# Adaptive-norm recurrent mixer, product-key expert layer, attention and gated feed-forward

A Trainium2 kernel in Tile, and a series of changes to it. Each change is traced through the code, then its result is given.

`first` computes the modulation rows and a convolution and recurrent mixer, `peer` applies a product-key expert layer, and `second` applies attention and a gated feed-forward. Many matrix products go through `proj`, which loads a weight block, splits it into high and low parts, lets `mm3` issue three TensorE matmuls per contraction tile into one PSUM tile, and hands that tile to a callback. The generator `ada_rest` is stepped in the callbacks of projections: each step loads one weight row set and scales it into `acc` on VectorE, and `ada_sum` reduces `acc` over partitions by matmuls against ones. In `peer`, 384 tokens go through all 128 expert blocks, while the last 128 tokens use gathered rows. Tiles come from pools with a fixed number of slots per tag, and semaphores are generated from the program order of reads and writes; the `after` edges only pace the schedule.

## The inputs

The reference program's inputs, by name, type and shape:

~~~text
x: float32 [1, 512, 1024]
c: float32 [1, 1024]
w_ada: float32 [1, 1024, 6144]
b_ada: float32 [1, 6144]
norm1_g: float32 [1, 1024]
w_in: float32 [1, 1024, 2560]
conv_a_w: float32 [1, 3, 512]
conv_b_w: float32 [1, 4, 512]
conv_b_b: float32 [1, 512]
w_r: float32 [1, 8, 64, 64]
b_r: float32 [1, 8, 64]
w_i: float32 [1, 8, 64, 64]
b_i: float32 [1, 8, 64]
lru_lambda: float32 [1, 8, 64]
gn_a: float32 [1, 512]
gn_b: float32 [1, 512]
w_out: float32 [1, 1024, 1024]
norm2_g: float32 [1, 1024]
w_q: float32 [1, 1024, 1024]
sub_keys: float32 [1, 8, 2, 128, 64]
expert_u: float32 [1, 16384, 1024]
expert_v: float32 [1, 16384, 1024]
final_g: float32 [1024]
positions_2: int32 [1, 512]
norm_mix_g_2: float32 [1, 1024]
w_in_2: float32 [1, 1024, 4008]
b_forget_2: float32 [1, 8]
q_a_norm_g_2: float32 [1, 256]
w_q_up_2: float32 [1, 256, 768]
kv_a_norm_g_2: float32 [1, 128]
w_kv_up_2: float32 [1, 128, 1024]
w_branch_a_2: float32 [1, 512, 1024]
w_branch_b_2: float32 [1, 512, 1024]
b_gate_2: float32 [1, 2048]
w_out_2: float32 [1, 1024, 1024]
norm_ffn_g_2: float32 [1, 1024]
w_ffn_gate_2: float32 [1, 1024, 2816]
w_ffn_up_2: float32 [1, 1024, 2816]
w_ffn_down_2: float32 [1, 2816, 1024]
norm_final_g_2: float32 [1024]
~~~

## The kernel

This version passes the check below. Parts that the changes do not touch are left out, as marked.

~~~python
from contextlib import ExitStack
import numpy as np
import concourse.bass as bass
import concourse.tile as tile
from concourse import mybir
F32 = mybir.dt.float32
F32R = mybir.dt.float32r
F16 = mybir.dt.float16
I32 = mybir.dt.int32
U32 = mybir.dt.uint32
AF = mybir.ActivationFunctionType
ALU = mybir.AluOpType
AX = mybir.AxisListType
PSUM = bass.MemoryType.PSUM
DRAM = bass.MemoryType.DRAM
P = 128
T = 512
D = 1024
KT = D // P
TD = 384
RING = 22
SP = 66
U_EVERY = 3.5
G_EVERY = 4
W_ACT = 1.0
W_BOTH = 4.3
W_V = 1.9
LAST = 3
NE = 128
TB = 16
NTB = TD // TB
W_IN = (0, 1, 4, 5, 2, 3, 6, 7, 8, 9)
HEADS = {7: (0, 4, 5, 6, 7), 16: (1, 2), 19: (3,)}
GATE_A = (1, 4, 5, 7)
GATE_B = (1, 3, 5, 6)
ADA_IN = {2: (2, 2), 3: (2, 2), 6: (2, 1), 7: (2, 1), 8: (2, 0)}
EPS = 1e-6
NEG = -3.0e38
FF = 2816
FT = FF // P
ROWS = [16 // (a + 1) for a in range(16)]
STARTS = [sum(ROWS[:a]) for a in range(16)]
NCAND = sum(ROWS)
VECS = [("c", 8), ("b_ada", 48), ("norm1", 8), ("norm2", 8), ("final", 8), ("tap_a", 12), ("tap_b", 16),
# ... lines 45 to 47 left out
VOFF = {}
# ... lines 49 to 52 left out
NV = _o
class K:
    def __init__(self, tc, a, ctx):
        self.tc, self.nc, self.a, self.ctx = tc, tc.nc, a, ctx
    def pool(self, name, bufs=1, space=None, ctx=None, side=None):
        kw = {} if space is None else {"space": space}
        if side:
            kw["side"] = side
        if space is not DRAM:
            kw["reuse_waits"] = "tile"
        return (ctx or self.ctx).enter_context(self.tc.tile_pool(name=name, bufs=bufs, **kw))
    def v(self, name, i=0, n=1):
        o, w = VOFF[name]
        return self.vec[:, o + i:o + i + n]
    def after(self, ins, before):
        self.tc.add_manual_dep(ins.ins, before.ins.name, mybir.DependencyInfo(
            mybir.DependencyClass.NoSync, mybir.DependencyReason.SCHED_ONLY), reason="pace")
    def split(self, hi, lo, src, eng=None):
        self.nc.scalar.activation(hi, src, AF.Copy)
        (eng or self.nc.vector).tensor_tensor(lo, src, hi.bitcast(F32), op=ALU.subtract)
    def wload(self, src, cols):
        raw = self.rawp.tile([P, 2048], F32, name="raw")
        self.nc.sync.dma_start(raw[:, :cols], src)
        return raw
    def wsplit(self, raw, pool=None, name=None, bufs=2, eng=None):
        cols = raw.shape[1]
        if pool is None:
            hi = self.whp.tile([P, 1024], F32R, name="whi")
            lo = self.wlp.tile([P, 1024], F32R, name="wlo")
        else:
            hi, lo = [pool.tile([P, cols], F32R, name=name + x, bufs=bufs) for x in "hl"]
        self.split(hi[:, :cols], lo[:, :cols], raw, eng)
        return hi, lo
    def mm3(self, out, trip, start=True, stop=True):
        nc = self.nc
        n = len(trip)
        first = None
        for i, (wh, wl, xh, xl) in enumerate(trip):
            ins = nc.tensor.matmul(out, wh, xh, start=start and i == 0, stop=False)
            first = first or ins
            nc.tensor.matmul(out, wh, xl, start=False, stop=False)
            nc.tensor.matmul(out, wl, xh, start=False, stop=stop and i == n - 1)
        return first
    def proj(self, blocks, kt, xh, xl, fn, psp, nb=256, m=P, tag="mm", ntok=T, behind=(), pre=None, eng=None, order=None, last=0):
        n = 0
        order = order or range(kt)
        xh, xl = [x if isinstance(x, list) else [x[:, k] for k in range(kt)] for x in (xh, xl)]
        for i, src in enumerate(blocks):
            raw = pre if i == 0 and pre is not None else self.wload(src, kt * nb)
            g = max(1, 1024 // nb)
            ws = []
            for k0 in range(0, kt, g):
                kn = min(g, kt - k0)
                h, l = self.wsplit(raw[:, k0 * nb:(k0 + kn) * nb], eng=eng)
                ws += [(h[:, i * nb:(i + 1) * nb], l[:, i * nb:(i + 1) * nb]) for i in range(kn)]
            pss = [None] * (nb // m)
            n0 = n
            def part(j, ks):
                s = slice(j * m, (j + 1) * m)
                if ks[0] == order[0]:
                    pss[j] = psp(n0 + j) if callable(psp) else psp.tile([P, T], F32, name="mm", tag=tag)
                first = self.mm3(pss[j][:m, :ntok],
                                 [(ws[k][0][:, s], ws[k][1][:, s], xh[k][:, :ntok], xl[k][:, :ntok]) for k in ks],
                                 start=ks[0] == order[0], stop=ks[-1] == order[-1])
                if ks[0] == order[0] and n0 + j < len(behind):
                    self.after(first, behind[n0 + j])
            cut = kt - last if last and i == 0 else 0
            if cut:
                for j in range(nb // m):
                    part(j, order[:cut])
            for j in range(nb // m):
                part(j, order[cut:])
                fn(n, pss[j])
                n += 1
    def stat(self, st, sq, first, last, tts=range(T // P)):
        nc = self.nc
        for tt in tts:
            ins = nc.tensor.matmul(st[:, tt:tt + 1], sq[:, tt * P:(tt + 1) * P], self.ones[:, :1],
                             start=first and tt == 0, stop=last and tt == tts[-1], skip_group_check=True)
        return ins
    def sumsq(self, st, n, src, acc, sq, eng=None):
        nc = self.nc
        sq = acc if n == 0 else sq
        nc.scalar.activation(sq, src, AF.Square)
        if 0 < n < KT - 1:
            (eng or nc.vector).tensor_tensor(acc, acc, sq, op=ALU.add)
        if n >= KT - 2:
            self.stat(st, acc if n < KT - 1 else sq, n == KT - 2, n == KT - 1)
    def rstd(self, out, st, n):
        nc = self.nc
        nc.vector.tensor_scalar(out, st, 1.0 / n, EPS, op0=ALU.mult, op1=ALU.add)
        nc.vector.reciprocal(out, out)
        nc.scalar.activation(out, out, AF.Sqrt)
    def bcast(self, out, tok, tts=range(T // P)):
        for tt in tts:
            ins = self.nc.tensor.transpose(out[:, tt * P:(tt + 1) * P], tok[:, tt:tt + 1].to_broadcast([P, P]),
                                           self.ident)
        return ins
    def build(self):
# ... lines 152 to 157 left out
        self.vec = cp.tile([P, NV], F32, name="vec")
        nc.sync.dma_start(self.vec, a["vec"])
        self.ones = cp.tile([P, P], F32, name="ones")
        nc.vector.memset(self.ones, 1.0)
        jp = cp.tile([P, P], I32, name="jp")
        nc.gpsimd.iota(jp, pattern=[[1, P]], base=0, channel_multiplier=-1)
        self.ident = cp.tile([P, P], F32, name="ident")
        nc.vector.tensor_scalar(self.ident, jp, 0.0, None, op0=ALU.is_equal)
        self.ada = cp.tile([P, 6, KT], F32, name="ada")
        self.A1 = cp.tile([P, KT], F32, name="A1")
        self.A2 = cp.tile([P, KT], F32, name="A2")
        dp = self.pool("x1d", 1, DRAM)
        self.x1d = dp.tile([P, KT, T], F32, name="x1d")
        self.csd = dp.tile([P, T], F32, name="csd")
        self.resd = dp.tile([P, KT, T], F32, name="resd")
        self.hh = hp.tile([P, KT, T], F32R, name="hh")
        self.hl = hp.tile([P, KT, T], F32R, name="hl")
        self.rt = cp.tile([P, 3, 4], F32, name="rt")
        self.fm = cp.tile([P, KT], F32, name="fm")
        nc.vector.tensor_tensor(self.fm, self.v("final", 0, 8), self.v("nmix", 0, 8), op=ALU.mult)
        self.h2g = cp.tile([P, D], F32, name="h2g")
# ... lines 179 to 181 left out
    def log1p(self, out, e, s, s2, acc):
        nc = self.nc
        nc.vector.tensor_scalar(acc, e, 2.0, None, op0=ALU.add)
        nc.vector.reciprocal(acc, acc)
        nc.vector.tensor_tensor(s, e, acc, op=ALU.mult)
        nc.vector.tensor_tensor(s2, s, s, op=ALU.mult)
        nc.vector.tensor_scalar(acc, s2, 2.0 / 17, 2.0 / 15, op0=ALU.mult, op1=ALU.add)
        for n in (13, 11, 9, 7, 5, 3, 1):
            nc.vector.tensor_tensor(acc, acc, s2, op=ALU.mult)
            nc.vector.tensor_scalar(acc, acc, 2.0 / n, None, op0=ALU.add)
        nc.vector.tensor_tensor(out, acc, s, op=ALU.mult)
    def first(self):
        nc, tc, a = self.nc, self.tc, self.a
        with ExitStack() as ctx:
            sp = self.pool("f1", 1, ctx=ctx)
            wk = self.pool("f2", 2, ctx=ctx)
            xres = self.pool("x0", 1, None, ctx, "right").tile([P, KT, T], F32, name="xres")
            psp = self.pool("fps", 3, PSUM, ctx)
            pst = self.pool("fst", 1, PSUM, ctx)
            psr = self.pool("fpr", 2, PSUM, ctx)
            hh, hl = self.hh, self.hl
            y = sp.tile([P, 8, T], F32, name="y")
            rg = sp.tile([P, 4, T], F32, name="rg")
            ig = sp.tile([P, 4, T], F32, name="ig")
            th = sp.tile([P, 4, T], F32, name="th")
            def ada_row(acc, s, k):
                sc = cact[:, k:k + 1]
                if k:
                    self.row = nc.vector.scalar_tensor_tensor(acc, s, sc, acc, op0=ALU.mult, op1=ALU.add)
                else:
                    nc.vector.tensor_scalar(acc, s, sc, None, op0=ALU.mult)
            def ada_part(part, bufs):
                acc = wk.tile([P, D], F32, name="acc", bufs=1) if part else \
                    rg[:, :2].rearrange("p a t -> p (a t)")
                for q in range(4):
                    raw = bufs[q] if q < len(bufs) else self.rawp.tile([P, 4, T], F32, name="raw")
                    raw = raw.rearrange("p a t -> p (a t)")
                    nc.sync.dma_start(raw.rearrange("p (k n) -> p k n", k=2), a["w_ada"][part, :, 2 * q:2 * q + 2])
                    for k in range(2):
                        ada_row(acc, raw[:, k * D:(k + 1) * D], 2 * q + k)
                return lambda: ada_sum(part, acc)
            def ada_rest():
                bufs = [x[:, 2 * i:2 * i + 2].rearrange("p a t -> p (a t)") for x in (th, rg) for i in range(2)]
                for n, part in enumerate((2, 4, 3, 5)):
                    i = 2 * (n % 2)
                    acc = ig[:, i:i + 2].rearrange("p a t -> p (a t)")
                    for k in range(KT):
                        nc.gpsimd.dma_start(bufs[k % 4], a["w_ada"][part, :, k])
                        ada_row(acc, bufs[k % 4], k)
                        if k == KT - 1:
                            ada_sum(part, acc)
                        yield
            def ada_sum(part, acc):
                ps = pst.tile([P, KT], F32, name="adp")
                for j0, j1 in ((0, 2), (2, KT)) if part == 0 else ((0, KT),):
                    for j in range(j0, j1):
                        nc.tensor.matmul(ps[:, j:j + 1], acc[:, j * P:(j + 1) * P], self.ones[:, :1],
                                         start=True, stop=True)
                    ins = nc.vector.tensor_tensor(self.ada[:, part, j0:j1], ps[:, j0:j1],
                                                  self.v("b_ada", part * 8 + j0, j1 - j0), op=ALU.add)
                    self.row = self.row if j0 else ins
            cact = sp.tile([P, KT], F32, name="cact")
            nc.scalar.activation(cact, self.v("c", 0, 8), AF.Silu)
            for k in range(0, KT, 4):
                nc.sync.dma_start(xres[:, k:k + 4], a["xT"][:, k:k + 4])
            ada_part(1, [y[:, :4], y[:, 4:], rg, ig])()
            nc.vector.scalar_tensor_tensor(self.A1, self.ada[:, 1], 1.0, self.v("norm1", 0, 8),
                                           op0=ALU.add, op1=ALU.mult)
            st = pst.tile([P, 4], F32, name="st")
            sacc = sp.tile([P, T], F32, name="sacc")
            for k in range(KT):
                self.sumsq(st, k, xres[:, k], sacc, wk.tile([P, T], F32, name="sq"), nc.gpsimd)
            rt = sp.tile([P, 4], F32, name="rt")
            self.rstd(rt, st, D)
            R1 = psr.tile([P, T], F32, name="R", tag="R")
# ... lines 257 to 270 left out
            pre = self.rawp.tile([P, 2048], F32, name="raw")
            first = nc.sync.dma_start(pre, a["w_in"][W_IN[0]])
            nl = sp.tile([P, 8, 4], F32, name="nl")
# ... lines 274 to 284 left out
            wrh = sp.tile([P, 8 * P], F32R, name="wrh")
            wrl = sp.tile([P, 8 * P], F32R, name="wrl")
            self.split(wrh, wrl, wri, nc.gpsimd)
            sel = sp.tile([P, 2], F32, name="sel")
# ... lines 289 to 292 left out
            def conv(out, xp, taps, n, bias=None):
                if bias is None:
                    nc.vector.tensor_scalar(out, xp[:, n - 1:n - 1 + T], taps[:, n - 1:n], None, op0=ALU.mult)
                else:
                    nc.vector.tensor_scalar(out, xp[:, n - 1:n - 1 + T], taps[:, n - 1:n], bias,
                                            op0=ALU.mult, op1=ALU.add)
                for k in range(n - 1):
                    nc.vector.scalar_tensor_tensor(out, xp[:, k:k + T], taps[:, k:k + 1], out,
                                                   op0=ALU.mult, op1=ALU.add)
            def zfn(n, ps):
                if n < 4:
                    xp = wk.tile([P, T + 3], F32, name="xp")
                    nc.vector.memset(xp[:, :3], 0.0)
                    nc.scalar.activation(xp[:, 3:], ps, AF.Copy)
                    xh = wk.tile([P, T], F32, name="xh")
                    conv(xh, xp, self.v("tap_b", 4 * n, 4), 4, self.v("conv_b", n))
                    xhh = wk.tile([P, T], F32R, name="xhh")
                    xhl = wk.tile([P, T], F32R, name="xhl")
                    self.split(xhh, xhl, xh)
                    for g, (dst, b) in enumerate(((rg, "b_r"), (ig, "b_i"))):
                        pr = psr.tile([P, T], F32, name="pr", tag="R")
                        w = slice((g * 4 + n) * P, (g * 4 + n + 1) * P)
                        self.mm3(pr, [(wrh[:, w], wrl[:, w], xhh, xhl)])
                        nc.scalar.activation(dst[:, n], pr, AF.Sigmoid, bias=self.v(b, n))
                    nc.vector.tensor_tensor(ig[:, n], ig[:, n], xh, op=ALU.mult)
                    if n == 3:
                        lru()
                elif n < 8:
                    ge = wk.tile([P, T], F32, name="ge")
                    nc.scalar.activation(ge, ps, AF.Gelu_apprx_tanh)
                    nc.vector.tensor_tensor(y[:, n], y[:, n], ge, op=ALU.mult)
                    if n in HEADS:
                        head_stats(HEADS[n])
                else:
                    c, w = divmod(n - 8, 3)
                    if w == 0:
                        gcs[c] = wk.tile([P, T], F32, name="gc")
                        nc.scalar.activation(gcs[c], ps, AF.Copy)
                    elif w == 1:
                        xp = wk.tile([P, T + 3], F32, name="xp")
                        nc.vector.memset(xp[:, :2], 0.0)
                        nc.vector.tensor_tensor(xp[:, 2:2 + T], gcs[c], ps, op=ALU.mult)
                        cv = wk.tile([P, T], F32, name="cv")
                        conv(cv, xp, self.v("tap_a", 3 * c, 3), 3)
                        gcs[c] = cv
                    else:
                        nc.vector.tensor_tensor(y[:, c], gcs[c], ps, op=ALU.mult)
                        if n in HEADS:
                            head_stats(HEADS[n])
            def lru():
# ... lines 343 to 346 left out
                for c in range(4):
                    a2 = wk.tile([P, T], F32, name="a2")
# ... lines 349 to 355 left out
            def head_stats(cs):
                n = len(cs)
                hs = pst.tile([P, n, 4, 2], F32, name="hs", tag="hs", bufs=1)
                for i, c in enumerate(cs):
                    sq = wk.tile([P, T], F32, name="sq")
                    nc.scalar.activation(sq, y[:, c], AF.Square)
                    for tt in range(4):
                        nc.tensor.matmul(hs[:, i, tt], sq[:, tt * P:(tt + 1) * P], sel, start=True, stop=True)
                r = wk.tile([P, n, 4, 2], F32, name="hr")
                self.rstd(r, hs, 64)
                for i, c in enumerate(cs):
                    rr = wk.tile([P, 4, 2, 64], F32, name="hrr")
                    nc.scalar.activation(rr, r[:, i, :, :, None].to_broadcast([P, 4, 2, 64]), AF.Copy)
                    R = psr.tile([P, T], F32, name="R", tag="R")
                    for tt in range(4):
                        nc.tensor.transpose(R[:, tt * P:(tt + 1) * P], rr[:, tt].rearrange("p h d -> p (h d)"),
                                            self.ident)
                    g = self.v("gn_a", c) if c < 4 else self.v("gn_b", c - 4)
                    nc.vector.scalar_tensor_tensor(y[:, c], y[:, c], g, R, op0=ALU.mult, op1=ALU.mult)
            rest = ada_rest()
            def ada_steps(n):
                for _ in range(n):
                    next(rest, None)
            for i in W_IN:
                def fn(n, ps):
                    zfn(2 * i + n, ps)
                    ada_steps(ADA_IN.get(i, (0, 0))[n])
                self.proj([a["w_in"][i]], KT, hh, hl, fn, psp, pre=pre if i == W_IN[0] else None,
                          eng=nc.gpsimd if i in W_IN[:2] else None)
            nc.vector.scalar_tensor_tensor(self.A2, self.ada[:, 4], 1.0, self.v("norm2", 0, 8),
                                           op0=ALU.add, op1=ALU.mult)
            for c in range(KT):
                self.split(hh[:, c], hl[:, c], y[:, c])
            st2 = pst.tile([P, 4], F32, name="st2", tag="st")
            def ofn(n, ps):
                nc.vector.scalar_tensor_tensor(xres[:, n], ps, self.ada[:, 2, n:n + 1], xres[:, n],
                                               op0=ALU.mult, op1=ALU.add)
                self.sumsq(st2, n, xres[:, n], sacc, wk.tile([P, T], F32, name="sq"))
                ada_steps(2)
            self.proj([a["w_out"][i] for i in range(4)], KT, hh, hl, ofn, psp,
                      order=(4, 5, 6, 7, 0, 1, 2, 3), last=1)
            nc.sync.dma_start(self.x1d, xres)
            rt2 = sp.tile([P, 4], F32, name="rt2")
            self.rstd(rt2, st2, D)
            R2 = psr.tile([P, T], F32, name="R", tag="R")
            self.bcast(R2, rt2)
            hg = th[:, :2].rearrange("p a (b t) -> p (a b) t", t=P)
            for k in range(KT):
                t = wk.tile([P, T], F32, name="t")
                nc.vector.scalar_tensor_tensor(t, xres[:, k], self.A2[:, k:k + 1], R2, op0=ALU.mult, op1=ALU.mult)
                b = self.ada[:, 3, k:k + 1]
                nc.scalar.activation(hh[:, k], t, AF.Identity, bias=b)
                nc.vector.scalar_tensor_tensor(hl[:, k], t, b, hh[:, k].bitcast(F32), op0=ALU.add, op1=ALU.subtract)
                if TD < T:
                    nc.vector.tensor_scalar(hg[:, k], t[:, TD:], b, None, op0=ALU.add)
                    if k % 4 == 3:
                        tp = psr.tile([P, T], F32, name="tp", tag="R")
                        for j in range(4):
                            nc.tensor.transpose(tp[:, j * P:(j + 1) * P], hg[:, k - 3 + j], self.ident)
                        nc.scalar.activation(self.h2g[:, (k - 3) * P:(k + 1) * P], tp, AF.Copy)
    def topk(self, tile_i, sc, tkp, consts, res):
        nc = self.nc
        stc, wtc, btc = consts
        s1 = tkp.tile([P, 16, 16], F32, name="s1")
        ix = tkp.tile([P, 16, 16], U32, name="ix")
# ... lines 421 to 435 left out
        cand = tkp.tile([P, 8, NCAND], F32, name="cand")
# ... lines 437 to 444 left out
        bv = tkp.tile([P, 8, 16], F32, name="bv")
        bp = tkp.tile([P, 8, 16], U32, name="bp")
# ... lines 447 to 458 left out
        e = tkp.tile([P, 16, 8], F32, name="e")
# ... lines 460 to 462 left out
        sm = tkp.tile([P, 8], F32, name="sm")
# ... lines 464 to 467 left out
        pos = tkp.tile([P, 16, 8], F16, name="pos")
        nc.vector.tensor_copy(pos, bp.rearrange("p h k -> p k h"))
        ij = tkp.tile([P, 2, 16, 8], F16, name="ij")
        nc.vector.tensor_copy(ij, ix.rearrange("p (h c) r -> p c r h", c=2))
        di = tkp.tile([P, 16, 8], F16, name="di")
# ... lines 473 to 476 left out
        ge = tkp.tile([P, 16, P], F16, name="ge")
        nc.vector.tensor_tensor(ge, pf[:, None, :].to_broadcast([P, 16, P]), stc, op=ALU.is_ge)
        m = tkp.tile([P, 16, P], F16, name="m")
        def tree(out):
            for n in (8, 4, 2):
                nc.vector.tensor_tensor(m[:, :n], m[:, :n], m[:, n:2 * n], op=ALU.add)
            nc.vector.tensor_tensor(out, m[:, 0], m[:, 1], op=ALU.add)
        def by_head(x):
            return x[:, :, None, :].to_broadcast([P, 16, 16, 8])
# ... lines 486 to 491 left out
        bb = tkp.tile([P, P], F16, name="bb")
# ... lines 493 to 500 left out
    def peer(self):
        nc, tc, a = self.nc, self.tc, self.a
        hh, hl = self.hh, self.hl
        NT = TD // P
        with ExitStack() as ctx:
            gd = self.pool("gdram", 1, DRAM, ctx)
            gdram = gd.tile([NTB, P, P, TB], F32, name="gdram")
# ... lines 508 to 513 left out
            def u_step(e, eng=None):
                if e % 2 == 0:
                    uraw[0] = self.wload(a["uT"][e // 2], 2048)
                z = (e % 2) * D
                hi, lo = (w.rearrange("p (k n) -> p k n", k=KT) for w in self.wsplit(uraw[0][:, z:z + D], eng=eng))
                ps = pact.tile([P, TD], F32, name="act")
                self.mm3(ps, [(hi[:, k], lo[:, k], hh[:, k, :TD], hl[:, k, :TD]) for k in range(KT)])
                if e < SP:
                    r = pers.tile([P, TD], F32, name="sp", bufs=2)
                    nc.scalar.activation(r, ps, AF.Gelu)
                    nc.sync.dma_start(actd[e], r)
                else:
                    r = rp.tile([P, TD], F32, name="ring", bufs=RING)
                    nc.scalar.activation(r, ps, AF.Gelu)
                    ring[e] = r
            def act(e):
                if e >= SP:
                    return ring.pop(e)
                r = pers.tile([P, TD], F32, name="sp", bufs=2)
                nc.sync.dma_start(r, actd[e])
                return r
            gres = {n: pers.tile([P, P], F32, name="gr" + n) for n in "ijg"}
            gidx = pers.tile([P, P], I32, name="gidx")
            dots = pers.tile([P, P], F32, name="dots")
            grp = self.pool("grow", 3, ctx=ctx)
            coef = [None]
            acc = [None]
            def behind(ins):
                if coef[0] is not None:
                    self.after(ins, coef[0])
            def gather(n, k):
                row = grp.tile([P, D], F32, name="row")
                nc.gpsimd.indirect_dma_start(out=row, out_offset=None, in_=a[n],
                                             in_offset=bass.IndirectOffsetOnAxis(ap=gidx[:, k:k + 1], axis=0))
                return row
            def gsteps():
                for k in range(P):
                    row = gather("eu", k)
                    behind(nc.vector.scalar_tensor_tensor(row, row, 1.0, self.h2g, op0=ALU.mult, op1=ALU.mult,
                                                          accum_out=dots[:, k:k + 1]))
                    yield
                nc.scalar.activation(dots, dots, AF.Gelu)
                nc.vector.tensor_tensor(dots, dots, gres["g"], op=ALU.mult)
                for k in range(P):
                    row = gather("ev", k)
                    if k == 0:
                        nc.vector.tensor_scalar(acc[0], row, dots[:, k:k + 1], None, op0=ALU.mult)
                    else:
                        behind(nc.vector.scalar_tensor_tensor(acc[0], row, dots[:, k:k + 1], acc[0], op0=ALU.mult,
# ... lines 563 to 565 left out
            actd = gd.tile([max(SP, 1), P, TD], F32, name="actd")
            scd = gd.tile([T // P, P, 16 * P], F32, name="scd")
            with ExitStack() as pctx:
# ... lines 569 to 571 left out
                kh = kp.tile([P, 8, 256], F32R, name="kh")
                kl = kp.tile([P, 8, 256], F32R, name="kl")
                raw = self.wload(a["keys"], 2048)
                self.split(kh.rearrange("p a b -> p (a b)"), kl.rearrange("p a b -> p (a b)"), raw)
                qh = kp.tile([P, 8, T], F32R, name="qh")
                ql = kp.tile([P, 8, T], F32R, name="ql")
                def qfn(n, ps):
                    self.split(qh[:, n], ql[:, n], ps)
                self.proj([a["w_q"][i] for i in range(4)], KT, hh, hl, qfn, pps, tag="pps")
                tr = stp.tile([P, 4, T], F32, name="tr", tag="scst")
# ... lines 582 to 584 left out
                hpi = kp.tile([P, 1], F32, name="hpi")
# ... lines 586 to 588 left out
                for tt in reversed(range(T // P)):
                    s = slice(tt * P, (tt + 1) * P)
                    sc = stp.tile([P, 16 * P], F32, name="scst")
                    for hp in range(4):
                        ps = pps.tile([P, T], F32, name="scp", tag="pps")
# ... lines 594 to 599 left out
            with ExitStack() as pctx:
# ... lines 601 to 606 left out
                stc = kp.tile([P, 16, P], F16, name="stc")
                wtc = kp.tile([P, 16, P], F16, name="wtc")
                btc = kp.tile([P, 16, P], F16, name="btc")
# ... lines 610 to 613 left out
                io32 = kp.tile([P, P], I32, name="io32")
                nc.gpsimd.iota(io32, pattern=[[1, P]], base=0, channel_multiplier=0)
                iota4 = kp.tile([P, P, 4], F16, name="iota4")
                nc.vector.tensor_copy(iota4, io32[:, :, None].to_broadcast([P, P, 4]))
                def scores(tt):
                    sc = scp.tile([P, 16, P], F32, name="sc")
                    nc.sync.dma_start(sc.rearrange("p a b -> p (a b)"), scd[tt])
                    return sc
                def gates(tt, res):
                    pt = pps.tile([P, 3, P], F32, name="pt", tag="pps")
                    for n, x in enumerate("ijg"):
                        nc.tensor.transpose(pt[:, n], res[x], self.ident)
                    it = tkp.tile([P, 2, P], F16, name="it", bufs=2)
                    nc.vector.tensor_copy(it, pt[:, :2])
                    gs = tkp.tile([P, P], F32, name="gs", bufs=2)
                    nc.vector.tensor_scalar(gs, pt[:, 2], 2048.0, None, op0=ALU.mult)
                    gt = tkp.tile([P, 2, P], F16, name="gt", bufs=2)
# ... lines 631 to 633 left out
                    for b in range(P // TB):
                        stage = ohp.tile([P, P, TB], F32, name="stage")
                        for half in range(2):
                            t0 = b * TB + half * 8
                            def bc(x):
                                return x[:, t0:t0 + 8].rearrange("p (g t) -> p g t", t=4)[:, :, None, :] \
                                    .to_broadcast([P, 2, P, 4])
                            io = iota4[:, None].to_broadcast([P, 2, P, 4])
                            oj, oi, oa = [ohp.tile([P, 2, P, 4], F16, name=x) for x in ("oj", "oi", "oa")]
# ... lines 643 to 646 left out
                            for q in range(2):
                                ps = pgs.tile([P, 4, P], F32, name="pg")
# ... lines 649 to 656 left out
                def chain():
# ... lines 658 to 660 left out
                    for n, tt in enumerate(order):
                        res = gres if tt == NT else {n: tkp.tile([P, P], F32, name="tr" + n, bufs=2) for n in "ijg"}
# ... lines 663 to 667 left out
                        else:
                            gf = tkp.tile([P, P], F32, name="gf")
# ... lines 670 to 675 left out
                for cost in chain():
                    due += cost
                    if self.early >= 0:
                        owed += cost
                        while owed > G_EVERY and self.early < P:
                            owed -= G_EVERY
                            next(gs)
                            self.early += 1
                    while due > U_EVERY and todo:
                        due -= U_EVERY
                        u_step(todo.pop(0), nc.gpsimd)
                for e in todo:
                    u_step(e, nc.gpsimd)
            epi = self.pool("epi", 1, ctx=ctx)
            vp = self.pool("vp", 2, ctx=ctx)
            pout = self.pool("pout", 1, PSUM, ctx)
            outs = [[pout.tile([P, 512], F32, name=f"po{tt}{d}") for tt in range(NT)] for d in range(2)]
            vraw = {}
            G = {}
            late = []
            def v_step(e):
# ... lines 697 to 699 left out
                if e % 8 == 0:
                    G[0] = vp.tile([P, NTB, 8, TB], F32, name="G")
                    nc.sync.dma_start(G[0], gdram[:, :, e:e + 8, :].rearrange("b j i t -> j b i t"))
                c = vp.tile([P, TD], F32, name="cf")
                coef[0] = nc.vector.tensor_tensor(c.rearrange("p (b t) -> p b t", t=TB),
                                                  act(e).rearrange("p (b t) -> p b t", t=TB),
                                                  G[0][:, :, e % 8, :], op=ALU.mult)
                ch = vp.tile([P, TD], F32R, name="ch", bufs=LAST)
                cl = vp.tile([P, TD], F32R, name="cl", bufs=LAST)
                self.split(ch, cl, c)
                vh, vl = self.wsplit(vraw[0][:, z:z + D])
                def half(d):
                    w = slice(d * 512, (d + 1) * 512)
                    for tt in range(NT):
                        s = slice(tt * P, (tt + 1) * P)
                        self.mm3(outs[d][tt], [(ch[:, s], cl[:, s], vh[:, w], vl[:, w])],
                                 start=e == 0, stop=e == NE - 1)
# ... lines 717 to 721 left out
            acc[0] = epi.tile([P, D], F32, name="acc")
# ... lines 723 to 725 left out
            for e in range(NE):
# ... lines 727 to 730 left out
                while done < self.early + left * at / total:
                    next(gs, None)
                    done += 1
            for _ in gs:
                pass
            rctx.close()
            self.x2 = x2 = {}
            ot = []
            def evac(d):
                ot.clear()
                for tt in range(NT):
                    o = epi.tile([P, 512], F32, name="ot", bufs=2 * NT)
                    self.evac = nc.scalar.activation(o, outs[d][tt], AF.Copy)
                    ot.append(o)
                if TD < T:
                    ot.append(acc[0][:, d * 512:(d + 1) * 512])
            def turn(k):
                x1 = x2[k] = epi.tile([P, T], F32, name="x1", bufs=6)
                nc.sync.dma_start(x1, self.x1d[:, k])
                tp = pact.tile([P, T], F32, name="tpo", tag="act")
                for tt in range(T // P):
                    nc.tensor.transpose(tp[:, tt * P:(tt + 1) * P], ot[tt][:, (k % 4) * P:(k % 4 + 1) * P],
                                        self.ident)
                nc.vector.scalar_tensor_tensor(x2[k], tp, self.ada[:, 5, k:k + 1], x1,
                                               op0=ALU.mult, op1=ALU.add)
                fm = self.fm[:, k:k + 1]
                nc.scalar.activation(hh[:, k], x2[k], AF.Copy, scale=fm)
                nc.vector.scalar_tensor_tensor(hl[:, k], x2[k], fm, hh[:, k].bitcast(F32),
                                               op0=ALU.mult, op1=ALU.subtract)
                nc.sync.dma_start(self.resd[:, k], x2[k])
            evac(0)
            todo = list(range(4))
# ... lines 763 to 793 left out
    def attend(self, q, k, v, nq, scale, bias, out, row, pools):
# ... lines 795 to 797 left out
        for qt in range(nq):
            n = (qt + 1) * P
            s = slice(qt * P, n)
            S = pss.tile([P, T], F32, name="S")
# ... lines 802 to 804 left out
            lg = wk.tile([P, T], F32, name="lg", bufs=5)
            sm = wk.tile([P, 4], F32, name="sm", bufs=5)
# ... lines 807 to 813 left out
            pt = pst.tile([P, 4, P], F32, name="pt", tag="pt")
# ... lines 815 to 817 left out
        o = psv.tile([P, T], F32, name="o", tag="o")
# ... lines 819 to 825 left out
    def second(self):
        nc, tc, a = self.nc, self.tc, self.a
        hh, hl, x2 = self.hh, self.hl, self.x2
        NQ = T // P
        dr = self.pool("sdram", 1, DRAM)
        n8d = dr.tile([8, T], F32, name="n8d")
        gated = dr.tile([16, P, T], F32, name="gated")
        up = self.pool("sU", 1, None, None, "right")
        with ExitStack() as octx:
# ... lines 835 to 842 left out
            def unit(tag):
                return up.tile([P, 4, T], F32, name="u" + tag, tag=tag)
            def bank(n):
                pool, tag = ((pss, "S"), (psm, "mm"), (pss, "S"), (psg, "g"), (pst, "pt"), (pst, "pt"))[n % 6]
                return pool.tile([P, T], F32, name="mm", tag=tag)
            cs = op.tile([P, T], F32, name="cs")
            nc.sync.dma_start(cs, self.csd)
            E = op.tile([P, 96], F32, name="E")
            nc.vector.tensor_copy(E, self.ident[:, :96])
            nc.vector.tensor_copy(E[96:, 64:96], self.ident[96:, 96:])
            mA = op.tile([P, T], F32, name="mA")
            mB = op.tile([P, T], F32, name="mB")
# ... lines 855 to 870 left out
            st = psx.tile([P, 2, NQ], F32, name="st", tag="x")
# ... lines 872 to 881 left out
            Rr = op.tile([P, T], F32, name="Rr")
            Rp = psx.tile([P, T], F32, name="Rp", tag="x")
# ... lines 884 to 887 left out
            cqn = [op.tile([P, 2, T], F32R, name=f"cqn{i}") for i in range(2)]
            ckn = [op.tile([P, T], F32R, name=f"ckn{i}") for i in range(2)]
            ks = [[op.tile([P, T], F32R, name=f"k{i}{n}") for i in range(2)] for n in range(2)]
            c8, n8 = ub[:8, 2], ub[:8, 3]
            cT = op.tile([P, NQ, 8], F32, name="cT")
            yf = op.tile([P, 4, T], F32, name="yf")
            def rope(t, ps):
                nc.vector.tensor_tensor(t, cs, ps, op=ALU.mult)
                o = psx.tile([P, T], F32, name="ro", tag="x")
                nc.tensor.matmul(o[:96], E, t, start=True, stop=True)
                return o
            cqs = []
            def norm(tiles, g, n, dst):
                st = psv.tile([P, 4], F32, name="stn", tag="o")
# ... lines 902 to 905 left out
                r = wk.tile([P, 4], F32, name="nr")
                self.rstd(r, st, n)
                R = psv.tile([P, T], F32, name="Rn", tag="o")
# ... lines 909 to 913 left out
            def forget(sp):
                z = ua[:8, 3]
                nc.vector.tensor_scalar(z, sp[:8], self.v("b_forget")[:8], None, op0=ALU.add)
                p = psx.tile([P, NQ, 8], F32, name="zT", tag="x")
# ... lines 918 to 925 left out
                p = psx.tile([P, T], F32, name="lf", tag="x")
# ... lines 927 to 932 left out
                p = psx.tile([P, NQ, 8], F32, name="cTp", tag="x")
# ... lines 934 to 956 left out
            def gate_tiles():
                def fn(n, ps):
                    t = wk.tile([P, T], F32, name="gt", tag="t3", bufs=3)
                    nc.vector.tensor_tensor(t, Rr, ps, op=ALU.mult)
                    nc.sync.dma_start(gated[gi[0]], t)
                    gi[0] += 1
                for i in range(8):
                    self.proj([a["w_in2"][8 + i]], KT, hh, hl, fn, psg, tag="g", behind=self.anchor)
                    yield
# ... lines 966 to 976 left out
            def qk(dst, scale):
                def fn(n, ps):
                    t = wk.tile([P, T], F32, name="qt", tag="t3", bufs=3)
                    nc.vector.scalar_tensor_tensor(t, ps, scale, Rr, op0=ALU.mult, op1=ALU.mult)
                    self.split(dst[n][0], dst[n][1], t)
                return fn
            def va_proj(blk):
# ... lines 984 to 988 left out
                for tt in range(NQ):
# ... lines 990 to 992 left out
                    t = wk.tile([P, 256], F32, name="vt", tag="t3", bufs=3)
                    nc.vector.tensor_scalar(t, ps[:, :256], rt[:, 2, tt:tt + 1], None, op0=ALU.mult)
                    self.split(va[blk][0][:, tt], va[blk][1][:, tt], t)
            for half in range(2):
# ... lines 997 to 1003 left out
                for h in range(4 * half, 4 * half + 4):
                    pr, row = h // 2, 64 * (h % 2)
                    pq = pr - 2 * half
                    if h == 0:
                        nb = psx.tile([P, T], F32, name="nb", tag="x")
                        nc.tensor.matmul(nb, self.ident[:8, h:h + 1].to_broadcast([8, P]), n8, start=True, stop=True)
                    else:
                        nb = wk.tile([P, T], F32, name="nb")
                        nc.sync.dma_start(nb, n8d[h:h + 1].to_broadcast([P, T]))
                    def bias(qt, b):
                        n = (qt + 1) * P
                        nc.vector.scalar_tensor_tensor(b[:, :n], nb[:, :n], cT[:, qt, h:h + 1], mA[:, T - n:],
                                                       op0=ALU.add, op1=ALU.add)
                        return b[:, :n]
# ... lines 1018 to 1036 left out
            for tt in range(NQ):
                s = slice(tt * P, (tt + 1) * P)
                ps = psm.tile([P, T], F32, name="mm")
                self.mm3(ps, [(ckn[0][:, s], ckn[1][:, s], h[:, :512], l[:, :512])])
                self.split(vb[0][:, tt], vb[1][:, tt], ps)
            for hd in range(8):
# ... lines 1043 to 1045 left out
                ps = psm.tile([P, T], F32, name="mm")
# ... lines 1047 to 1053 left out
                ps = psm.tile([P, T], F32, name="mm")
# ... lines 1055 to 1095 left out
        Rp = psv.tile([P, T], F32, name="xR", tag="o")
        self.bcast(Rp, self.rt[:, 0])
        nc.scalar.activation(Rx, Rp, AF.Copy)
        st = psx.tile([P, 4], F32, name="fst", tag="x")
        def ofn(n, ps):
            r = ur[:, n % 2]
            nc.sync.dma_start(r, self.resd[:, n])
            nc.vector.scalar_tensor_tensor(r, r, self.v("final", n), Rx, op0=ALU.mult, op1=ALU.mult)
            nc.vector.tensor_tensor(hm[n], r, ps, op=ALU.add)
            self.sumsq(st, n, hm[n], us[:, 2], us[:, n % 2])
            g = self.v("nffn", n)
            nc.scalar.activation(hh[:, n], hm[n], AF.Copy, scale=g)
            nc.vector.scalar_tensor_tensor(hl[:, n], hm[n], g, hh[:, n].bitcast(F32),
                                           op0=ALU.mult, op1=ALU.subtract)
# ... lines 1110 to 1112 left out
        rt = tp.tile([P, 4], F32, name="frt")
        self.rstd(rt, st, D)
        Rp = psv.tile([P, T], F32, name="fR", tag="o")
        self.bcast(Rp, rt)
        Rf = tp.tile([P, T], F32, name="Rf")
        nc.scalar.activation(Rf, Rp, AF.Copy)
        slots = [u[:, i].bitcast(F32R) for u in [unit(x) for x in ("ph", "pl", "0", "1", "2", "3")] for i in range(4)]
        slots += [tp.tile([P, T], F32R, name=f"ah{i}") for i in range(2 * FT - len(slots))]
        ah = [slots[::2], slots[1::2]]
        sil = [None, None]
        def gfn(n, ps):
            t = wk.tile([P, T], F32, name="ft", bufs=3)
            nc.vector.tensor_tensor(t, Rf, ps, op=ALU.mult)
            if n % 2 == 0:
                sil[1] = nc.scalar.activation(t, t, AF.Silu)
                sil[0] = t
            else:
                nc.vector.tensor_tensor(t, t, sil[0], op=ALU.mult)
                self.split(ah[0][n // 2], ah[1][n // 2], t)
        self.proj([a["w_gu"][i] for i in range(FT)], KT, hh, hl, gfn, bank)
        st3 = psx.tile([P, 4], F32, name="ost", tag="x")
        sacc = tp.tile([P, T], F32, name="sacc")
        rt3 = tp.tile([P, 4], F32, name="ort")
        wd = [tp.tile([P, 3 * P], F32R, name=f"wd{i}") for i in range(2)]
        self.after(nc.scalar.activation(rt3, self.ones[:, :4], AF.Sqrt), sil[1])
        def down(ps, w, half, k0, k1, s):
            h, l = w
            return self.mm3(ps[:, s], [(h[:, (k - k0) * P:(k - k0 + 1) * P], l[:, (k - k0) * P:(k - k0 + 1) * P],
                                 ah[0][half * 11 + k][:, s], ah[1][half * 11 + k][:, s]) for k in range(k0, k1)],
                     start=half == 0 and k0 == 0, stop=half == 1 and k0 == 8)
        def groups(n, own=None):
            for half in range(2):
                raw = self.wload(a["w_dn"][n, half], 1408)
                for k0, k1 in ((0, 8), (8, 11)):
                    w = own if own and half and k0 else None
                    if w:
                        self.split(w[0], w[1], raw[:, k0 * P:k1 * P])
                    yield w or self.wsplit(raw[:, k0 * P:k1 * P]), half, k0, k1
        for n in range(KT - 1):
# ... lines 1152 to 1155 left out
            self.sumsq(st3, n, hm[n], sacc, wk.tile([P, T], F32, name="sq"))
        n = KT - 1
        sq = wk.tile([P, T], F32, name="sq")
        hs = [slice(0, T // 2), slice(T // 2, T)]
        pss2 = [bank(n + i) for i in range(2)]
        def finish(i):
            s, tts = hs[i], range(2 * i, 2 * i + 2)
            nc.vector.tensor_tensor(hm[n][:, s], hm[n][:, s], pss2[i][:, s], op=ALU.add)
            nc.scalar.activation(sq[:, s], hm[n][:, s], AF.Square)
            marks.append(self.stat(st3, sq, False, True, tts))
            self.rstd(rt3[:, 2 * i:2 * i + 2], st3[:, 2 * i:2 * i + 2], D)
            R3 = psv.tile([P, T], F32, name="oR", tag="o")
            marks.append(self.bcast(R3, rt3, tts))
            return R3
        def scale(i, R3):
            s = hs[i]
            for k in range(KT):
                nc.vector.scalar_tensor_tensor(hm[k][:, s], hm[k][:, s], self.v("nfin", k), R3[:, s],
                                               op0=ALU.mult, op1=ALU.mult)
                if k % 2:
                    nc.sync.dma_start(a["out"][k - 1:k + 1, :, s].rearrange("k p t -> p k t"),
                                      uv[k // 4][:, k % 4 - 1:k % 4 + 1, s])
        gs = list(groups(n, wd))
        marks = []
        for i in range(2):
# ... lines 1181 to 1184 left out
            scale(i, finish(i))
def _blocks(w, nb):
    k, n = w.shape
    return np.ascontiguousarray(w.reshape(k // P, P, n // nb, nb).transpose(2, 1, 0, 3)).reshape(n // nb, P, -1)
def _cols(v):
    return np.asarray(v).reshape(-1, P).T
INV_FREQ = [1.0, 0.5623413324356079, 0.3162277638912201, 0.17782793939113617, 0.10000000149011612,
# ... lines 1192 to 1194 left out
def layout(i):
# ... lines 1196 to 1200 left out
    def put(name, m):
        c, w = VOFF[name]
        vec[:m.shape[0], c:c + w] = m
# ... lines 1204 to 1223 left out
    put("invf", np.tile(np.asarray(INV_FREQ, f), 8)[:, None])
# ... lines 1225 to 1268 left out
def kernel(**inputs):
# ... lines 1270 to 1273 left out
    aps = {n: nc.dram_tensor(f"in_{n}_dram", x.shape, mybir.dt.from_np(x.dtype), kind="ExternalInput").ap()
           for n, x in arrays.items()}
    aps["out"] = nc.dram_tensor("out_0_dram", (KT, P, T), F32, kind="ExternalOutput").ap()
# ... lines 1277 to 1283 left out
~~~

## The check

Each version is built for the chip and then run in the instruction-level simulator with its race detector on. The run must end, and the outputs must be finite and agree with the reference within bounds. A version can fail by a data race (a PSUM bank conflict among them), a semaphore race, a deadlock, NaN or inf, wrong values, a read of memory that it has not written, or a refusal by the build. The simulator fills memory that was never written with NaN and refuses most reads of bytes that still belong to an earlier tile. Tile gives a tile its slot at its first write; tiles of one tag take their slots in the order in which the code first writes them, while other ready work may be reordered; a deadlock over slots is found when the kernel is built.

## Change 1, to the kernel above

~~~diff
--- before.py
+++ after.py
@@ -105,24 +105,14 @@
                 kn = min(g, kt - k0)
                 h, l = self.wsplit(raw[:, k0 * nb:(k0 + kn) * nb], eng=eng)
                 ws += [(h[:, i * nb:(i + 1) * nb], l[:, i * nb:(i + 1) * nb]) for i in range(kn)]
-            pss = [None] * (nb // m)
-            n0 = n
-            def part(j, ks):
+            for j in range(nb // m):
+                ps = psp(n) if callable(psp) else psp.tile([P, T], F32, name="mm", tag=tag)
                 s = slice(j * m, (j + 1) * m)
-                if ks[0] == order[0]:
-                    pss[j] = psp(n0 + j) if callable(psp) else psp.tile([P, T], F32, name="mm", tag=tag)
-                first = self.mm3(pss[j][:m, :ntok],
-                                 [(ws[k][0][:, s], ws[k][1][:, s], xh[k][:, :ntok], xl[k][:, :ntok]) for k in ks],
-                                 start=ks[0] == order[0], stop=ks[-1] == order[-1])
-                if ks[0] == order[0] and n0 + j < len(behind):
-                    self.after(first, behind[n0 + j])
-            cut = kt - last if last and i == 0 else 0
-            if cut:
-                for j in range(nb // m):
-                    part(j, order[:cut])
-            for j in range(nb // m):
-                part(j, order[cut:])
-                fn(n, pss[j])
+                first = self.mm3(ps[:m, :ntok], [(ws[k][0][:, s], ws[k][1][:, s], xh[k][:, :ntok], xl[k][:, :ntok])
+                                                 for k in order or range(kt)])
+                if n < len(behind):
+                    self.after(first, behind[n])
+                fn(n, ps)
                 n += 1
     def stat(self, st, sq, first, last, tts=range(T // P)):
         nc = self.nc
~~~

The change replaces `proj`'s `part` helper and the split first block of `last` with one loop that takes a PSUM tile, runs a single `mm3` over all of `order`, and calls `fn`. Two things are to be checked: whether `mm3`'s default `start` and `stop` open and close exactly one accumulation over every `k`, and whether each `ps` from `psp` or `bank` gets its slot at first write for every caller.

`mm3` has the defaults `start=True, stop=True`; it passes `start=start and i == 0` to the first product and `stop=stop and i == n - 1` to the last. With `kt` 8 and `nb` 256, `g` is 4, so two `wsplit` calls put 8 entries into `ws`, and `order or range(kt)` names each index once. One tile receives 24 matmuls, of which the first alone starts and the last alone stops. The Trainium skill's page "PSUM — Partial Sum Buffer" says that a starting matmul clears written bits only in its own bank. A [128, 512] fp32 tile fills one bank, so no sum elsewhere is cut.

Each trip of `for j in range(nb // m):` draws `ps`, writes it and passes it to `fn` before the next draw. `zfn`, `ofn`, `qfn` and `gfn` read `ps` inside the call and keep no reference. With these callbacks a later tile's first write therefore waits only for accesses already traced, and one slot per tag would suffice. `n` rises once per trip, so `bank` and `behind` receive 0, 1, 2 and onward.

Verdict: it passes the check.

Result: the version passed the check.

## Change 2, on top of change 1

~~~diff
--- before.py
+++ after.py
@@ -33,7 +33,6 @@
 HEADS = {7: (0, 4, 5, 6, 7), 16: (1, 2), 19: (3,)}
 GATE_A = (1, 4, 5, 7)
 GATE_B = (1, 3, 5, 6)
-ADA_IN = {2: (2, 2), 3: (2, 2), 6: (2, 1), 7: (2, 1), 8: (2, 0)}
 EPS = 1e-6
 NEG = -3.0e38
 FF = 2816
@@ -93,9 +92,8 @@
             nc.tensor.matmul(out, wh, xl, start=False, stop=False)
             nc.tensor.matmul(out, wl, xh, start=False, stop=stop and i == n - 1)
         return first
-    def proj(self, blocks, kt, xh, xl, fn, psp, nb=256, m=P, tag="mm", ntok=T, behind=(), pre=None, eng=None, order=None, last=0):
+    def proj(self, blocks, kt, xh, xl, fn, psp, nb=256, m=P, tag="mm", ntok=T, behind=(), pre=None, eng=None, order=None):
         n = 0
-        order = order or range(kt)
         xh, xl = [x if isinstance(x, list) else [x[:, k] for k in range(kt)] for x in (xh, xl)]
         for i, src in enumerate(blocks):
             raw = pre if i == 0 and pre is not None else self.wload(src, kt * nb)
@@ -194,39 +192,33 @@
             rg = sp.tile([P, 4, T], F32, name="rg")
             ig = sp.tile([P, 4, T], F32, name="ig")
             th = sp.tile([P, 4, T], F32, name="th")
-            def ada_row(acc, s, k):
-                sc = cact[:, k:k + 1]
-                if k:
-                    self.row = nc.vector.scalar_tensor_tensor(acc, s, sc, acc, op0=ALU.mult, op1=ALU.add)
-                else:
-                    nc.vector.tensor_scalar(acc, s, sc, None, op0=ALU.mult)
-            def ada_part(part, bufs):
+            def ada_part(part, bufs=None):
                 acc = wk.tile([P, D], F32, name="acc", bufs=1) if part else \
                     rg[:, :2].rearrange("p a t -> p (a t)")
                 for q in range(4):
-                    raw = bufs[q] if q < len(bufs) else self.rawp.tile([P, 4, T], F32, name="raw")
+                    if bufs is None:
+                        raw = (th, rg, ig)[(4 * part + q) % 3]
+                    else:
+                        raw = bufs[q] if q < len(bufs) else self.rawp.tile([P, 4, T], F32, name="raw")
                     raw = raw.rearrange("p a t -> p (a t)")
-                    nc.sync.dma_start(raw.rearrange("p (k n) -> p k n", k=2), a["w_ada"][part, :, 2 * q:2 * q + 2])
+                    (nc.gpsimd if bufs is None else nc.sync).dma_start(
+                        raw.rearrange("p (k n) -> p k n", k=2), a["w_ada"][part, :, 2 * q:2 * q + 2])
                     for k in range(2):
-                        ada_row(acc, raw[:, k * D:(k + 1) * D], 2 * q + k)
-                return lambda: ada_sum(part, acc)
-            def ada_rest():
-                bufs = [x[:, 2 * i:2 * i + 2].rearrange("p a t -> p (a t)") for x in (th, rg) for i in range(2)]
-                for n, part in enumerate((2, 4, 3, 5)):
-                    i = 2 * (n % 2)
-                    acc = ig[:, i:i + 2].rearrange("p a t -> p (a t)")
-                    for k in range(KT):
-                        nc.gpsimd.dma_start(bufs[k % 4], a["w_ada"][part, :, k])
-                        ada_row(acc, bufs[k % 4], k)
-                        if k == KT - 1:
-                            ada_sum(part, acc)
-                        yield
-            def ada_sum(part, acc):
+                        s = raw[:, k * D:(k + 1) * D]
+                        sc = cact[:, 2 * q + k:2 * q + k + 1]
+                        if q or k:
+                            self.row = nc.vector.scalar_tensor_tensor(acc, s, sc, acc, op0=ALU.mult, op1=ALU.add)
+                        else:
+                            nc.vector.tensor_scalar(acc, s, sc, None, op0=ALU.mult)
+                return lambda *order: ada_sum(part, acc, *order)
+            def ada_sum(part, acc, order=None):
                 ps = pst.tile([P, KT], F32, name="adp")
                 for j0, j1 in ((0, 2), (2, KT)) if part == 0 else ((0, KT),):
                     for j in range(j0, j1):
-                        nc.tensor.matmul(ps[:, j:j + 1], acc[:, j * P:(j + 1) * P], self.ones[:, :1],
-                                         start=True, stop=True)
+                        ins = nc.tensor.matmul(ps[:, j:j + 1], acc[:, j * P:(j + 1) * P], self.ones[:, :1],
+                                               start=True, stop=True)
+                        if order and j == 0:
+                            self.after(ins, order)
                     ins = nc.vector.tensor_tensor(self.ada[:, part, j0:j1], ps[:, j0:j1],
                                                   self.v("b_ada", part * 8 + j0, j1 - j0), op=ALU.add)
                     self.row = self.row if j0 else ins
@@ -362,16 +354,14 @@
                                             self.ident)
                     g = self.v("gn_a", c) if c < 4 else self.v("gn_b", c - 4)
                     nc.vector.scalar_tensor_tensor(y[:, c], y[:, c], g, R, op0=ALU.mult, op1=ALU.mult)
-            rest = ada_rest()
-            def ada_steps(n):
-                for _ in range(n):
-                    next(rest, None)
             for i in W_IN:
-                def fn(n, ps):
-                    zfn(2 * i + n, ps)
-                    ada_steps(ADA_IN.get(i, (0, 0))[n])
-                self.proj([a["w_in"][i]], KT, hh, hl, fn, psp, pre=pre if i == W_IN[0] else None,
+                self.proj([a["w_in"][i]], KT, hh, hl, lambda n, ps: zfn(2 * i + n, ps), psp,
+                          pre=pre if i == W_IN[0] else None,
                           eng=nc.gpsimd if i in W_IN[:2] else None)
+                if i == 1:
+                    for part in (2, 4, 3):
+                        ada_part(part)()
+                    part5 = ada_part(5)
             nc.vector.scalar_tensor_tensor(self.A2, self.ada[:, 4], 1.0, self.v("norm2", 0, 8),
                                            op0=ALU.add, op1=ALU.mult)
             for c in range(KT):
@@ -381,14 +371,13 @@
                 nc.vector.scalar_tensor_tensor(xres[:, n], ps, self.ada[:, 2, n:n + 1], xres[:, n],
                                                op0=ALU.mult, op1=ALU.add)
                 self.sumsq(st2, n, xres[:, n], sacc, wk.tile([P, T], F32, name="sq"))
-                ada_steps(2)
             self.proj([a["w_out"][i] for i in range(4)], KT, hh, hl, ofn, psp,
-                      order=(4, 5, 6, 7, 0, 1, 2, 3), last=1)
+                      order=(4, 5, 6, 7, 0, 1, 2, 3))
             nc.sync.dma_start(self.x1d, xres)
             rt2 = sp.tile([P, 4], F32, name="rt2")
             self.rstd(rt2, st2, D)
             R2 = psr.tile([P, T], F32, name="R", tag="R")
-            self.bcast(R2, rt2)
+            part5(self.bcast(R2, rt2))
             hg = th[:, :2].rearrange("p a (b t) -> p (a b) t", t=P)
             for k in range(KT):
                 t = wk.tile([P, T], F32, name="t")
~~~

The change drops the stepped `ada_rest` generator and computes modulation parts 2, 4, 3 and 5 after input block 1, staging weights in `th`, `rg` and `ig`, with part 5's sum deferred. Two things are to be checked: whether `lru` has consumed `th`, `rg` and `ig` before the loads overwrite them, and whether part 5's `acc` stays intact until `part5` sums it behind `bcast`.

`W_IN` begins with 0 and 1, and block 1 gives `zfn` the numbers 2 and 3. `zfn(3, ps)` ends by calling `lru()`, so all of its accesses are traced before `if i == 1:`. The remaining calls, numbers 4 to 19, touch `ge`, `gcs` and `y`, and none of `th`, `rg` and `ig`. Each load into one of these overwrites a tracked tile, so it waits for every earlier reader; a reload likewise waits for the two products taken from the previous load. `hg` writes `th` after part 5's rows were read.

`acc` comes from `wk` under its own tag with `bufs=1`. Parts 2, 4 and 3 are summed at once by 8 matmuls each, after which the slot passes on. Part 5 draws last, no later printed line of `first` draws that tag, and the lambda keeps its own `part` and `acc`. `bcast` returns its last transpose; `self.after` puts the first matmul of the sum behind it, which is already TensorE's program order. `self.ada[:, 5]` is thus written before `turn` reads it.

Verdict: it passes the check.

Result: the version passed the check.

## Change 3, to the kernel above

~~~diff
--- before.py
+++ after.py
@@ -228,9 +228,8 @@
                     for k in range(KT):
                         nc.gpsimd.dma_start(bufs[k % 4], a["w_ada"][part, :, k])
                         ada_row(acc, bufs[k % 4], k)
-                        if k == KT - 1:
-                            ada_sum(part, acc)
                         yield
+                    ada_sum(part, acc)
             def ada_sum(part, acc):
                 ps = pst.tile([P, KT], F32, name="adp")
                 for j0, j1 in ((0, 2), (2, KT)) if part == 0 else ((0, KT),):
~~~

The change moves the `ada_sum` call in `ada_rest` from before the last `yield` of each part to after that part's loop, so it runs on the following `next`. Two things are to be checked: whether the steps of `ADA_IN` reach the sum that writes `self.ada[:, 4]` before `self.A2` reads it, and whether the steps in `ofn` reach the sum that writes `self.ada[:, 5]`.

`ADA_IN` grants 4, 4, 3, 3 and 2 steps at blocks 2, 3, 6, 7 and 8, so `next(rest, None)` is called 16 times before the `self.A2` line. Each part yields 8 times. Call 9 resumes behind part 2's last `yield`, runs its sum and does row 0 of part 4. Call 16 does row 7 of part 4 and stops at `yield`. The sum for part 4 needs call 17, which first comes inside `ofn`, written after the `self.A2` line. `ada_sum` writes only `self.ada[:, part, j0:j1]`, so the sums already run leave `self.ada[:, 4]` alone. No write precedes the read, no dependency holds it back, and VectorE reads eight unwritten columns of `ada`.

`ofn` runs 8 times with 2 steps, calls 17 to 32. Call 25 sums part 3, and call 32 stops at part 5's row 7. The sum for part 5 needs call 33, which never comes, so `turn` reads `self.ada[:, 5, k:k+1]` unwritten too. `turn` works on results computed from `hh`, which `self.A2` scales, so the `self.A2` read is met first.

Verdict: it reads memory that it has not written, or goes out of bounds.

Result: the version read memory that it had not written, or went out of bounds.

~~~text
RuntimeError: Attempt to read data for sbuf tensor ada_78 (id: 10) accessed memory that's uninitialized
~~~
